# A change to a kernel

A Trainium2 kernel in raw Bass. Each change is traced through the code before it is run; then its result is given, and at the end why.

## The inputs

From the reference program:

~~~python
D_MODEL = 2048
BATCH = 1
SEQ = 256
DEPTH = 1
DEC_BATCH = 8
DEC_SEQ = 1
PAST_LEN = 256
PAGE_SIZE = 128
MIX_WIDTH = D_MODEL
ATT_WIDTH = MIX_WIDTH // 2
CONV_WIDTH = MIX_WIDTH - ATT_WIDTH
V_DIM = 128
N_ATT_HEADS = ATT_WIDTH // V_DIM
QK_HALF = V_DIM // 2
QK_DIM = 2 * QK_HALF
CONV_K = 3
N_GROUPS = 4
EXPERTS_PER_GROUP = 8
N_EXPERTS = N_GROUPS * EXPERTS_PER_GROUP
TOP_K = 2
D_EXPERT = D_MODEL // 4
MOE_BLOCK = 128
Q_BLOCK = 128
EPS = 1e-6
IN_COLS = 3 * ATT_WIDTH + 3 * CONV_WIDTH
kernel_name = "hybrid_diffattn_shortconv_hiermoe_step"
_drawn_inputs = setup_inputs
def setup_inputs(seed: int = 0) -> dict:
    key = jax.random.key(seed)
    ks = jax.random.split(key, 26)
    f32 = jnp.float32
    def nrm(k, shape, scale):
        return jax.random.normal(k, shape, f32) * scale
    n_pages = PAST_LEN // PAGE_SIZE
    n_used = DEC_BATCH * n_pages
    n_pool = n_used + max(1, n_used // 4)
    page_table = jax.random.permutation(ks[5], n_pool)[:n_used].reshape(DEC_BATCH, n_pages).astype(jnp.int32)
    return {
        "x_prompt": nrm(ks[0], (BATCH, SEQ, D_MODEL), 1.0),
        "x_sample": nrm(ks[1], (DEC_BATCH, DEC_SEQ, D_MODEL), 1.0),
        "cache_k": nrm(ks[2], (DEPTH, n_pool, PAGE_SIZE, N_ATT_HEADS, QK_DIM), 1.0),
        "cache_v": nrm(ks[3], (DEPTH, n_pool, PAGE_SIZE, N_ATT_HEADS, V_DIM), 1.0),
        "state_conv": nrm(ks[4], (DEPTH, DEC_BATCH, CONV_K - 1, CONV_WIDTH), 1.0),
        "page_table": page_table,
        "norm_mix": 1.0 + nrm(ks[6], (DEPTH, D_MODEL), 0.02),
        "w_in": nrm(ks[7], (DEPTH, D_MODEL, IN_COLS), D_MODEL ** -0.5),
        "g_q": 1.0 + nrm(ks[8], (DEPTH, QK_HALF), 0.02),
        "g_k": 1.0 + nrm(ks[9], (DEPTH, QK_HALF), 0.02),
        "lam_q1": nrm(ks[10], (DEPTH, QK_HALF), 0.1),
        "lam_k1": nrm(ks[11], (DEPTH, QK_HALF), 0.1),
        "lam_q2": nrm(ks[12], (DEPTH, QK_HALF), 0.1),
        "lam_k2": nrm(ks[13], (DEPTH, QK_HALF), 0.1),
        "g_sub": 1.0 + nrm(ks[14], (DEPTH, V_DIM), 0.02),
        "conv_w": nrm(ks[15], (DEPTH, CONV_K, CONV_WIDTH), CONV_K ** -0.5),
        "w_out": nrm(ks[16], (DEPTH, MIX_WIDTH, D_MODEL), MIX_WIDTH ** -0.5),
        "norm_ffn": 1.0 + nrm(ks[17], (DEPTH, D_MODEL), 0.02),
        "w_router_group": nrm(ks[18], (DEPTH, D_MODEL, N_GROUPS), D_MODEL ** -0.5),
        "b_router_group": nrm(ks[19], (DEPTH, N_GROUPS), 0.01),
        "w_router_expert": nrm(ks[20], (DEPTH, D_MODEL, N_EXPERTS), D_MODEL ** -0.5),
        "b_router_expert": nrm(ks[21], (DEPTH, N_EXPERTS), 0.01),
        "w_gate": nrm(ks[22], (DEPTH, N_EXPERTS, D_MODEL, D_EXPERT), D_MODEL ** -0.5),
        "w_up": nrm(ks[23], (DEPTH, N_EXPERTS, D_MODEL, D_EXPERT), D_MODEL ** -0.5),
        "w_down": nrm(ks[24], (DEPTH, N_EXPERTS, D_EXPERT, D_MODEL), D_EXPERT ** -0.5),
    }
def setup_inputs(seed=0):
    import zlib
    import numpy as np
    out = dict(_drawn_inputs(seed))
    spreads = {}
    factors = {'g_q': 3.228,
     'lam_q1': 5.193,
     'g_sub': 8.403,
     'b_router_group': 4.504,
     'b_router_expert': 26.83,
     'norm_ffn': 4.018}
    for name, (base, spread) in spreads.items():
        noise = np.random.default_rng([zlib.crc32(name.encode()), seed]).standard_normal(out[name].shape)
        drawn = base * np.exp(spread * noise) if base else spread * noise
        out[name] = __import__('jax').numpy.asarray(drawn.astype(out[name].dtype))
    for name, factor in factors.items():
        out[name] = (out[name] * factor).astype(out[name].dtype)
    return out
~~~

## The kernel

This version passes the check below. Parts that the changes do not touch are left out, as marked.

~~~python
from contextlib import ExitStack
import concourse.bass as bass
from concourse import mybir
F32 = mybir.dt.float32
I32 = mybir.dt.int32
ALU = mybir.AluOpType
ACT = mybir.ActivationFunctionType
AX = mybir.AxisListType
P = 128
D = 2048
KT = D // P
SEQ = 256
NB = 8
T = SEQ + NB
TT = 3
H = 8
HD = 128
HALF = HD // 2
ATT = H * HD
CONV = D - ATT
CT = CONV // P
PAST = 256
PAGE = 128
NPG = PAST // PAGE
GROUPS = 4
EPG = 8
NE = GROUPS * EPG
F = D // 4
FC = F // P
EPS = 1e-6
LAM_INIT = 0.8 - 0.6
FAR = -1e30
SLOTS = 8
UNIT = 4096
UC = UNIT // KT
TPU = UC // P
EG = 4
C = P // EG
NG = NE // EG
PASS_SLOTS = NE * C
MAXPASS = -(-T // C)
UPE = 6
UPG = UPE * EG
RG = 8
RE = RG + NE
FRONT = ([("q", u) for u in range(4)] + [("k", u) for u in range(4)] + [("v", u) for u in range(4)]
# ... lines 47 to 51 left out
NFRONT = len(FRONT)
COLUMN = {"q": 0, "k": ATT, "v": 2 * ATT, "B": 3 * ATT, "C": 3 * ATT + CONV, "X": 3 * ATT + 2 * CONV}
TILES = ([("q", h) for h in range(H)] + [("k", h) for h in range(H)] + [("v", h) for h in range(H)]
         + [(c, i) for i in range(CT) for c in "CXB"] + [("W", j) for j in range(KT)])
TILE_AT = {t: n for n, t in enumerate(TILES)}
BCX = 3 * H
PAGES_AT = [3, 3, 3, 3, 4, 0, 0, 0]
PAGES_BY = [sum(PAGES_AT[:i]) for i in range(CT + 1)]
NPAGES = NB * NPG
NIN = BCX + 3 * CT
HEAD0 = 2 * H + 2
SAMPLE0 = HEAD0 + 3 * H
PPU = 4
CONSTS = [("ident", P), ("ones", P), ("eps", 1), ("slope", 1), ("neg_c1", 1), ("c0", 1), ("kth", MAXPASS), ("token", NB),
          ("fold", C), ("blk", P), ("sel", H * NB), ("dist", SEQ), ("kpos", PAST)]
CONST_AT, _n = {}, 0
for _name, _w in CONSTS:
    CONST_AT[_name] = (_n, _n + _w)
    _n += _w
NCONST = _n
NFIRST = CONST_AT["fold"][0]
LATE = [("iota", P), ("tri", P), ("group", NE), ("pad", 512 - 2 * P - NE)]
# ... lines 74 to 77 left out
SLOPES = [2.0 ** (-8.0 * (h + 1) / H) for h in range(H)]
STEPS = [(t, j) for j in range(EG) for t in (0, 2, 1)]
NSTEPS = len(STEPS)
STEP_AT = {s: n for n, s in enumerate(STEPS)}
# ... lines 82 to 85 left out
NADDS = _n
MIX_BANKS = {s: (4, 5, 6, 7) for s in STEPS}
MIX_BANKS.update({(2, j): (2,) for j in range(EG)})
MIX_BANKS[(1, EG - 1)] = (0, 1, 3, 4)
Y_ORDER = [(0, g) for g in range(4)] + [(1, g) for g in range(4)] + [(2, 0), (2, 1), None, (2, 2), (2, 3)]
Y_BANKS = (4, 1, 2, 0)
NY = 12
# ... lines 93 to 95 left out
    def __init__(self, eng, sem):
        self.eng, self.sem, self.n, self.base = eng, sem, 0, 0
    def add(self, ins):
        ins.then_inc(self.sem, 1)
        self.n += 1
    def wait(self):
        self.eng.wait_ge(self.sem, self.base + self.n)
    def do(self, ins):
        self.add(ins)
        self.wait()
def build(nc, ins, outs):
    ctx = ExitStack()
    with ctx:
        def sb(name, shape, dt=F32):
            return ctx.enter_context(nc.sbuf_tensor(name, shape, dt))
        def sem(name):
            return ctx.enter_context(nc.semaphore(name))
# ... lines 113 to 121 left out
        xT_dram = nc.dram_tensor("xT_scratch", [P, KT, T], F32).ap()
        qrows_dram = nc.dram_tensor("qrows_scratch", [NB, ATT], F32).ap()
        bank = [ctx.enter_context(nc.psum_tensor(f"bank{i}", [P, 512], F32)) for i in range(8)]
        def const(name):
            a, b = CONST_AT[name]
            return consts[:, a:b]
        late0 = CONST_AT["dist"][0]
        def late(name):
            a, b = LATE_AT[name]
            return consts[:, late0 + a:late0 + b]
# ... lines 132 to 157 left out
        def piece(n):
            o[0] += n
            return small[:, o[0] - n:o[0]]
# ... lines 161 to 181 left out
        sqjunk = ring[:, SLOTS - 2, 0:D]
        spread = ring[:, SLOTS - 2, D:D + TT * P].rearrange("p (t c) -> p t c", t=TT)
        rstdB = ring[:, SLOTS - 3, D:D + T]
        sqjunk2 = ring[:, SLOTS - 3, 0:P]
        token_sums = ring[:, SLOTS - 3, P:P + NB]
        cold = ring[:, SLOTS - 3, 2 * P:3 * P]
        xs16 = xa[:, 2, 0:P]
# ... lines 189 to 215 left out
        def rt(n):
            o[0] += n
            return scratch[:, o[0] - n:o[0]].rearrange("p (t e) -> p t e", t=TT)
        def flat(n):
            o[0] += n
            return scratch[:, o[0] - n:o[0]]
# ... lines 222 to 229 left out
        both = both4[:, 0:TT * NE].rearrange("p (t e) -> p t e", t=TT)
# ... lines 231 to 253 left out
        raw_T = sem("raw_T")
# ... lines 255 to 257 left out
        spread_ready = sem("spread_ready")
        factors = sem("factors")
        factors_ready = sem("factors_ready")
        xT_copied = sem("xT_copied")
        xT_dve = sem("xT_dve")
        token_ready = sem("token_ready")
        token_summed = sem("token_summed")
        token_rooted = sem("token_rooted")
        xT_stored = sem("xT_stored")
        xT_in = [sem("xT_in0"), sem("xT_in1")]
# ... lines 268 to 356 left out
        def slot_of(n):
            return n % SLOTS
# ... lines 359 to 363 left out
        def arrived(eng, unit):
            s, value = front_at[unit]
            eng.wait_ge(slot_full[s], value)
        def used_wait(eng, n):
            kind, u = FRONT[n]
            if kind == "KP":
                eng.wait_ge(page_sum, PPU * (u + 1))
            elif kind == "QB":
                eng.wait_ge(page_mul, 8 * (u + 1))
            elif kind == "VP":
                eng.wait_ge(s_pv, u + 1)
            else:
                eng.wait_ge(tile_done, TILE_AT[(kind, TPU * u + TPU - 1)] + 1)
# ... lines 377 to 423 left out
            def stream_unit(g, j, i, s):
                half = i % 2
                src = (wg, wu, wd)[i // 2][bass.ds(g, 1), :, j, half * UNIT:(half + 1) * UNIT].rearrange("o p n -> p (o n)")
                sp.dma_start(ring[:, s, :], src).then_inc(slot_full[s], 16)
            def expert_used(m, it):
                j, i = divmod(m, UPE)
                if i in (0, 2):
                    sp.wait_ge(unit_used, it * (2 * EG) + (2 * j + i // 2 + 1))
                else:
                    sp.wait_ge({1: g_done, 3: u_done, 4: down_half, 5: down_done}[i], it * EG + (j + 1))
            def group(g, it):
                for j in range(EG):
                    for i in range(UPE):
                        m = j * UPE + i
                        s = slot_of(NFRONT + m)
                        expert_used(m - SLOTS, it)
                        stream_unit(g, j, i, s)
# ... lines 441 to 451 left out
            npass = sp.value_load(npass_sb[0:1, 0:1], min_val=1, max_val=MAXPASS)
            with sp.If(npass > 1):
                with sp.Fori(1, npass) as r:
                    with sp.Fori(0, NG) as g:
                        group(g, r * NG + g)
            with sp.Else():
                pass
            y = outs["y_prompt"].rearrange("o (t p) d -> (o t) p d", p=P)
            every = npass * (NG * NADDS)
            last = EG - 1
            def added(step, n):
                sp.wait_ge(mix_added, every + (ADDS_BY[step] + n))
            for t in range(2):
                for n in range(4):
                    added((t, last), n - 3)
                    cols = slice(512 * n, 512 * n + 512)
                    sp.dma_start(y[t][:, cols], xa[:, t, cols]).then_inc(y_stored, 16)
            sp.wait_ge(y_stored, 192)
            sp.wait_ge(state_stored, 16)
            sp.wait_ge(stored[0], STORED[0] + 16)
            sp.wait_ge(stored[1], STORED[1] + 16 * NB)
        @block.tensor
        def _(pe):
            pe.wait_ge(cold_zero, 1)
            for _ in range(10):
                pe.matmul(bank[7][:, 0:P], cold, cold, start=True, stop=True)
            pe.wait_ge(consts_in, 16)
            for t in range(2):
                pe.wait_ge(x_in[t], 16)
                for g in range(4):
                    if t == 1 and g == 3:
                        pe.wait_ge(xT_dve, 1)
                    for kk in range(4):
                        k = 4 * g + kk
                        m = pe.transpose(bank[(X0_BANKS, X1_BANKS)[t][g]][:, kk * P:(kk + 1) * P], xa[:, t, k * P:(k + 1) * P], ident)
                    m.then_inc(h_T, 1)
            pe.wait_ge(raw_in, 64)
            nr = 3 * CT + 2 * KT
            pe.transpose(bank[7][:, 0:nr], rawrows[0:nr, 0:P], ident[0:nr, 0:nr])
            pe.transpose(bank[7][:, P:2 * P], rawrows[:, P:2 * P], ident)
            pe.wait_ge(x_in[2], 16)
            pe.transpose(bank[7][:, 2 * P:3 * P], xs16, ident).then_inc(raw_T, 1)
            pe.wait_ge(spread_ready, 1)
            pe.wait_ge(xT_dve, 2)
            pe.matmul(bank[4][:, 0:P], const("ones"), spread[:, 0, :], start=True, stop=True).then_inc(factors, 1)
            pe.wait_ge(spread_ready, 2)
            pe.wait_ge(xT_dve, 3)
            pe.matmul(bank[5][:, 0:P], const("ones"), spread[:, 1, :], start=True, stop=True).then_inc(factors, 1)
            pe.wait_ge(token_ready, 1)
            pe.wait_ge(xT_dve, 4)
            pe.matmul(bank[6][:, 0:NB], const("ones"), token_sums, start=True, stop=True).then_inc(token_summed, 1)
            def bank_free(n):
                if n < 3:
                    pe.wait_ge(xT_copied, 1 + n)
                    return
                kind, i = TILES[n - 3]
                s, value = {"q": (qk_ready, i + 1), "k": (qk_ready, H + i + 1), "v": (v_copied, i + 1),
                            "C": (c_copied, i + 1), "X": (u_ready, i + 1), "B": (conv_ready, i + 1),
                            "W": (y_copied, i + 1)}[kind]
                pe.wait_ge(s, value)
            def tile(n):
                kind, i = TILES[n]
                unit = (kind, i // TPU)
                if n == 0:
                    pe.wait_ge(w0_half, 16)
                else:
                    arrived(pe, unit)
                bank_free(n)
                w = ring[:, front_at[unit][0], :].rearrange("p (k c) -> p k c", k=KT)
                order = range(KT)
                src = hT
                if kind == "W":
                    order = [*range(H, KT), *range(H)]
                    src = cat
                for n_k, k in enumerate(order):
                    if n == 0:
                        pe.wait_ge(h_ready, k + 1)
                    if n == 0 and k == KT // 2:
                        arrived(pe, unit)
                    if kind == "W" and n_k == 0 and i == 0:
                        pe.wait_ge(conv_ready, CT)
                    if kind == "W" and n_k == H and i == 0:
                        pe.wait_ge(o_ready, H + 1)
                    m = pe.matmul(bank[n % 3][:, 0:T], w[:, k, (i % TPU) * P:(i % TPU + 1) * P], src[:, k, :],
                                  start=n_k == 0, stop=n_k == KT - 1)
                m.then_inc(tile_done, 1)
            def half_sums(t):
                pe.wait_ge(squared, t + 1)
                if t == 0:
                    pe.wait_ge(consts2_in, 16)
                if t >= 1:
                    pe.wait_ge(rooted, t)
                pe.matmul(bank[3][:, 0:T], const("blk"), sq[t % 2], start=True, stop=True).then_inc(summed, 1)
            def rows(t):
                src = qkT[:, t, :] if t < 2 * H else vT[t % 2]
                if t < 2 * H:
                    pe.wait_ge(qk_ready, t + 1)
                else:
                    pe.wait_ge(v_copied, t - 2 * H + 1)
                if t >= 1:
                    pe.wait_ge(rows_out, t)
                if t >= H:
                    for i in range(2):
                        pe.transpose(bank[4][:, i * P:i * P + P], src[:, i * P:i * P + P], ident)
                pe.transpose(bank[4][0:NB, 2 * P:3 * P], src[:, SEQ:T], ident).then_inc(rows_T, 1)
            def head_sums(h):
                pe.wait_ge(o_squared, h + 1)
                if h >= 1:
                    pe.wait_ge(o_rooted, h)
                pe.matmul(bank[3][:, 0:SEQ], const("ones"), osq, start=True, stop=True).then_inc(o_summed, 1)
            def head_scores(h):
                pe.wait_ge(qk_ready, H + h + 1)
                if h >= 1:
                    pe.wait_ge(biased, h)
                for q0, q1, b0 in ((P, SEQ, 0), (0, P, SEQ)):
                    for c in range(2):
                        half = slice(c * HALF, (c + 1) * HALF)
                        m = pe.matmul(bank[5 + c][:, b0:b0 + q1], qkT[half, h, q0:q1], qkT[half, H + h, 0:q1],
                                      start=True, stop=True)
                m.then_inc(scores, 1)
            def head_turn(h):
                pe.wait_ge(diffed, h + 1)
                if h >= 1:
                    pe.wait_ge(o_ready, h)
                pe.transpose(bank[7][:, 0:P], diff[:, 2 * P:3 * P], ident)
                pe.transpose(bank[7][:, P:2 * P], diff[:, 0:P], ident)
                pe.transpose(bank[7][:, 2 * P:3 * P], diff[:, P:2 * P], ident).then_inc(diff_T, 1)
            def head_pv(h):
                pe.wait_ge(diffT_copied, h + 1)
                pe.wait_ge(v_rows, h + 1)
                pe.matmul(bank[7][:, 0:SEQ], vrow[:, 0, h * HD:(h + 1) * HD], diffT[:, 0:SEQ], start=True, stop=False)
                pe.matmul(bank[7][:, P:SEQ], vrow[:, 1, h * HD:(h + 1) * HD], diffT[:, SEQ:SEQ + P],
                          start=False, stop=True).then_inc(pv, 1)
            def sample_rows():
                pe.wait_ge(page_sum, NPAGES)
                pe.wait_ge(biased, H)
                for g in range(NPG):
                    pe.transpose(bank[5][:, g * PAGE:(g + 1) * PAGE],
                                 keysc[:, g, :, :, :].rearrange("p c h b -> p (c h b)"), ident)
                pe.wait_ge(self_ready, 1)
                pe.matmul(bank[6][:, 0:1], selfqk, const("ones")[:, 0:1], start=True, stop=True).then_inc(s_T, 1)
            def sample_keys():
                pe.wait_ge(s_probs, 1)
                for g in range(NPG):
                    pe.matmul(bank[6][:, g * H * NB:(g + 1) * H * NB], rowsc[:, g * PAGE:(g + 1) * PAGE], const("sel"),
                              start=True, stop=True)
                pe.matmul(bank[6][:, 2 * H * NB:3 * H * NB], const("ones"), selfsel, start=True, stop=True).then_inc(s_pair, 1)
            def sample_pv():
                pe.wait_ge(s_pair_copied, 2)
# ... lines 601 to 613 left out
            def sample_pick():
                pe.wait_ge(s_pv_copied, 2)
                pe.wait_ge(o_rooted, H)
                pick = ident.rearrange("p (j r h) -> p h r j", j=4, h=H)
                for h in range(H):
                    m = pe.matmul(bank[3][:, h * NB:(h + 1) * NB], pvrows[:, h * HD:(h + 1) * HD],
                                  pick[:, h, 0:2, :], start=True, stop=True)
                m.then_inc(s_picked, 1)
            def sample_sums():
                pe.wait_ge(o_squared, H + 1)
                pe.matmul(bank[4][:, 0:H * NB], const("ones"), osq[:, 0:H * NB], start=True, stop=True).then_inc(o_summed, 1)
            for n in range(NIN):
                tile(n)
# ... lines 627 to 647 left out
            def router_products(j):
                pe.wait_ge(y_copied, j + 1)
                if j == 0:
                    pe.wait_ge(wr_ready, 1)
                    pe.wait_ge(s_whole, 1)
                to = (bank[6][0:RE, 0:T], bank[7][64:64 + RE, 0:T])[j % 2]
                pe.matmul(to, wrv[:, j, :], yT[:, j, :], start=j < 2, stop=j >= KT - 2, skip_group_check=True
                          ).then_inc(router, 1)
            turned = [0]
            def y_turn(at):
                t, g = at
                n = P if t < 2 else NB
                to = bank[Y_BANKS[turned[0] % 4]]
                if turned[0] == 0:
                    pe.wait_ge(o_rooted, H + 1)
                if turned[0] >= 4:
                    pe.wait_ge(h2_ready, turned[0] - 3)
                for k in range(4):
                    m = pe.transpose(to[0:n, k * P:(k + 1) * P], yT[:, 4 * g + k, t * P:t * P + n], ident)
                m.then_inc(y_T, 1)
                turned[0] += 1
# ... lines 669 to 673 left out
            def keep_busy(n):
                for _ in range(n):
                    pe.matmul(bank[7][:, 0:P], ident, ident, start=True, stop=True)
# ... lines 677 to 679 left out
            for t in range(TT):
                n = P if t < 2 else NB
                m = pe.matmul(bank[3][0:n, P + t:P + t + 1], sacc[:, t * P:t * P + n], const("ones")[:, 0:1], start=True, stop=True)
            m.then_inc(sums2, 1)
            pe.wait_ge(logits_copied, 1)
# ... lines 685 to 689 left out
            for at in Y_ORDER:
# ... lines 691 to 697 left out
                pe.wait_ge(assigned, 2)
                pe.matmul(bank[3][:, NE:(TT + 1) * NE], const("ones"), before_.rearrange("p t e -> p (t e)"), start=False, stop=True,
                          skip_group_check=True).then_inc(ranked, 1)
            def gather(j, it):
# ... lines 702 to 721 left out
            def turn_rows(e, parts=range(4)):
                if parts[0] == 0:
                    pe.wait_ge(xrow_copied, e)
                for m_ in parts:
                    m = pe.transpose(bank[5][:, m_ * P:(m_ + 1) * P], xrow[:, m_ * P:(m_ + 1) * P], ident)
                if parts[-1] == 3:
                    m.then_inc(xe_T, 1)
# ... lines 729 to 737 left out
                    def weights(j, i):
                        m = j * UPE + i
                        s = slot_of(NFRONT + m)
                        before = sum(slot_of(NFRONT + x) == s for x in range(m + 1))
                        pe.wait_ge(slot_full[s], it * (16 * UPG // SLOTS) + (front_total[s] + 16 * before))
                        return ring[:, s, :]
                    def unit_products(j, b, i):
                        w = weights(j, 2 * b + i).rearrange("p (k f) -> p k f", f=F)
                        for x in range(8):
                            k, c = 8 * i + x, x % 4
                            m = pe.matmul(bank[b][c * C:(c + 1) * C, :], xeT[j % 2][:, (k % 4) * 4 + k // 4, :], w[:, x, :],
                                          start=i == 0 and x < 4, stop=i == 1 and x >= 4, skip_group_check=True)
                        m.then_inc((unit_used, (g_done, u_done)[b])[i], 1)
                    def fold(e):
                        pe.wait_ge(g_copied, e + 1)
                        pe.wait_ge(u_copied, e + 1)
                        pe.matmul(bank[3][0:C, :], const("fold"), g_sb, start=True, stop=True, skip_group_check=True)
                        pe.matmul(bank[3][C:2 * C, :], const("fold"), u_sb, start=True, stop=True, skip_group_check=True
                                  ).then_inc(folded, 1)
                    def turn_hidden(e):
                        for c in range(FC):
                            m = pe.transpose(bank[3][:, c * C:(c + 1) * C], hidden[:, c::FC], ident[C:2 * C, C:2 * C])
                        m.then_inc(hidden_T, 1)
                    def down(j, i):
                        w = weights(j, 4 + i).rearrange("p (c d) -> p c d", c=FC // 2)
                        for c in range(FC // 2):
                            for n in range(4):
                                m = pe.matmul(bank[2][n * C:(n + 1) * C, :], actT[:, i * FC // 2 + c, :], w[:, c, n * 512:(n + 1) * 512],
                                              start=i == 0 and c == 0, stop=i == 1 and c == FC // 2 - 1, skip_group_check=True)
                        m.then_inc((down_half, down_done)[i], 1)
                    def adds_done(step, n=0):
                        pe.wait_ge(mix_added, it * NADDS + (NADDS + ADDS_BY[step] + n))
# ... lines 770 to 782 left out
                    def turn_gate(j):
                        for t in range(TT):
                            for c in range(4):
                                m = pe.matmul(bank[5][c * C:(c + 1) * C, t * P:(t + 1) * P], gate[:, t, j * C:(j + 1) * C], ident,
                                              start=True, stop=True, skip_group_check=True)
                        m.then_inc(gate_T, 1)
# ... lines 789 to 817 left out
                        turn_rows(e + 2, (0, 1, 2))
                        pe.wait_ge(hidden_ready, e + 1)
                        turn_rows(e + 2, (3,))
                        turn_hidden(e)
                        pe.wait_ge(act_ready, e + 1)
                        if j >= 1:
                            adds_done((2, j - 1))
                        down(j, 0)
                        down(j, 1)
                    pe.wait_ge(ye_copied, it * EG + EG)
                    pe.wait_ge(xe_ready, it * EG + (EG + 1))
                    for t in (0, 2, 1):
                        mix((t, EG - 1))
        @block.scalar
        def _(act):
            A = nc.scalar.activation
            act.dma_start(consts[:, 0:NFIRST], ins["consts"][:, 0:NFIRST]).then_inc(consts_in, 16)
            act.wait_ge(zeroed, 1)
            A(nmax[:, 1:2], nmax[:, 0:1], ACT.Sqrt)
            act.dma_start(xs16, ins["x_sample"].rearrange("b o (k c) -> (b o k) c", c=P)).then_inc(x_in[2], 16)
            for part, src in ((rawrows[3 * CT + KT:3 * CT + 2 * KT, 0:P], ins["norm_mix"].rearrange("l (k p) -> (l k) p", p=P)),
                              (rawrows[3 * CT:3 * CT + KT, 0:P], ins["norm_ffn"].rearrange("l (k p) -> (l k) p", p=P)),
                              (rawrows[0:3 * CT, 0:P], ins["conv_w"].rearrange("l j (i p) -> (l j i) p", p=P)),
                              (rawrows[:, P:2 * P], ins["state_conv"].rearrange("l b j (i p) -> (l b j i) p", p=P))):
                act.dma_start(part, src).then_inc(raw_in, 16)
            act.wait_ge(x_in[0], 16)
            A(sqjunk, xa[:, 0, :], ACT.Square, accum_out=ssum[:, 0:1]).then_inc(sums1, 1)
            act.wait_ge(consts_in, 16)
            act.wait_ge(sums1, 1)
            A(srstd[:, 0:1], ssum[:, 0:1], ACT.Sqrt, bias=const("eps"), scale=1.0 / D).then_inc(sqrt1, 1)
            act.wait_ge(x_in[1], 16)
            A(sqjunk4, xa[:, 1, D // 2:], ACT.Square, accum_out=ssum[:, 3:4]).then_inc(sums1, 1)
            act.wait_ge(x_in[2], 16)
            A(sqjunk2, xs16, ACT.Square, accum_out=ssum[:, 2:3]).then_inc(sums1, 1)
            def copy_x1(g):
                act.wait_ge(h_T, 5 + g)
                A(cat[:, 4 * g:4 * g + 4, P:SEQ], bank[X1_BANKS[g]].rearrange("p (k c) -> p k c", k=4), ACT.Copy
                  ).then_inc(xT_copied, 1)
            act.wait_ge(sums1_dve, 2)
            A(srstd[:, 1:2], ssum[:, 1:2], ACT.Sqrt, bias=const("eps"), scale=1.0 / D).then_inc(sqrt1, 1)
            copy_x1(0)
            act.wait_ge(raw_T, 1)
            A(rawT, bank[7][:, 0:3 * CT + 2 * KT], ACT.Copy)
            A(cat[:, :, SEQ:T], bank[7][:, 2 * P:3 * P].rearrange("p (b k) -> p k b", k=KT), ACT.Copy).then_inc(raw_copied, 1)
            act.wait_ge(token_summed, 1)
            A(rstdB[:, SEQ:T], bank[6][:, 0:NB], ACT.Sqrt, bias=const("eps"), scale=1.0 / D).then_inc(token_rooted, 1)
            copy_x1(1)
            copy_x1(2)
            copy_x1(3)
            A(prevT, bank[7][:, P:2 * P], ACT.Copy).then_inc(raw_copied, 1)
            n_vecs = [0]
            def vec(dst, src):
                act.dma_start(dst, src).then_inc(vecs_in, 16)
                n_vecs[0] += 1
            for i, name in enumerate(("lam_q1", "lam_k1", "lam_q2", "lam_k2")):
                vec(lamraw[:, i * HALF:(i + 1) * HALF], ins[name].partition_broadcast(P).rearrange("p l d -> p (l d)"))
            for c in range(2):
                vec(gqk[c * HALF:(c + 1) * HALF, 0:1], ins["g_q"].rearrange("l (d o) -> (l d) o", o=1))
                vec(gqk[c * HALF:(c + 1) * HALF, 1:2], ins["g_k"].rearrange("l (d o) -> (l d) o", o=1))
            vec(gsub[:, 0:1], ins["g_sub"].rearrange("l (d o) -> (l d) o", o=1))
            vec(gffn, ins["norm_ffn"].rearrange("l (p k) -> (l p) k", k=KT))
            assert n_vecs[0] == VECS
            act.wait_ge(xT_copied, 4)
            act.wait_ge(raw_copied, 2)
            act.wait_ge(xT_dve, 4)
            act.dma_start(xT_dram, cat[:, :, :]).then_inc(xT_stored, 16)
            act.wait_ge(act_step, 1)
            A(lamv[:, 0:2], lamv[:, 0:2], ACT.Exp).then_inc(act_step, 1)
            n_stored = [0, 0]
            def square(t):
                act.wait_ge(tile_done, t + 1)
                if t >= 2:
                    act.wait_ge(summed, t - 1)
                A(sq[t % 2], bank[t % 3][:, 0:T], ACT.Square).then_inc(squared, 1)
            def root(t):
                act.wait_ge(summed, t + 1)
                if t >= 2:
                    act.wait_ge(qk_ready, t - 1)
                A(rstd[t % 2], bank[3][:, 0:T], ACT.Sqrt, bias=const("eps")).then_inc(rooted, 1)
            def copy_v(h):
                t = 2 * H + h
                act.wait_ge(tile_done, t + 1)
                if h >= 2:
                    act.wait_ge(rows_T, t - 1)
                A(vT[t % 2], bank[t % 3][:, 0:T], ACT.Copy)
                A(vTs[:, h * NB:(h + 1) * NB], bank[t % 3][:, SEQ:T], ACT.Copy).then_inc(v_copied, 1)
            def rows_outgoing(t):
                stage, s = kvstage[t % 2], stored[t % 2]
                cols = slice((t % H) * HD, (t % H + 1) * HD)
                act.wait_ge(rows_T, t + 1)
                if t < H:
# ... lines 909 to 933 left out
                n_stored[t % 2] += 32
            def head_root(h, cols=SEQ):
                act.wait_ge(o_summed, h + 1)
                if h >= 1:
                    act.wait_ge(o_ready, h)
                A(ord_[:, 0:cols], bank[3 if h < H else 4][:, 0:cols], ACT.Sqrt, bias=const("eps"), scale=1.0 / HD).then_inc(o_rooted, 1)
            for n in range(NIN):
                if n < 2 * H:
# ... lines 942 to 957 left out
                if stage == 0 and 0 <= h < H:
                    act.wait_ge(biased, h + 1)
                    for x in range(4):
                        a, b = ((0, 256), (256, 512), (512, 640), (640, 768))[x]
                        A(prob[:, a:b], prob[:, a:b], ACT.Exp, bias=nmax[:, x:x + 1], accum_out=esum[:, x:x + 1]).then_inc(exped, 1)
                if stage == 1 and 0 <= h < H:
                    act.wait_ge(diff_T, h + 1)
                    A(diffT, bank[7][:, 0:3 * P], ACT.Copy).then_inc(diffT_copied, 1)
                if stage == 2 and 0 <= h < H:
                    act.wait_ge(pv, h + 1)
                    A(osq, bank[7][:, 0:SEQ], ACT.Square).then_inc(o_squared, 1)
                if n == SAMPLE0:
                    act.wait_ge(s_biased, 1)
                    A(rowsc, rowsc, ACT.Exp, bias=nmax[:, 0:1], accum_out=esum[:, 0:1]).then_inc(s_exped, 1)
                if n == SAMPLE0 + 3:
                    act.wait_ge(s_whole, 1)
# ... lines 974 to 994 left out
            act.wait_ge(sums2, 1)
            A(rms[:, 0:2], bank[3][:, P:P + 2], ACT.Sqrt, bias=const("eps"), scale=1.0 / D).then_inc(rms_ready, 1)
            A(rms[0:NB, 2:3], bank[3][0:NB, P + 2:P + 3], ACT.Sqrt, bias=const("eps")[0:NB, :], scale=1.0 / D).then_inc(rms_ready, 1)
            n_turned = 0
            for at in Y_ORDER:
# ... lines 1000 to 1007 left out
            def copy_rows(e, first=False):
                act.wait_ge(gathered, e)
                if not first:
                    act.wait_ge(xe_T, e - 1)
                A(xrow, bank[4][:, :], ACT.Copy).then_inc(xrow_copied, 1)
# ... lines 1013 to 1028 left out
                        e = it * EG + j
                        act.wait_ge(g_done, e + 1)
                        A(g_sb, bank[0][:, :], ACT.Copy).then_inc(g_copied, 1)
                        def copy_gate():
                            act.wait_ge(gate_T, e + 1)
                            act.wait_ge(mixed, it * NSTEPS + (NSTEPS + (STEP_AT[(1, j - 1)] + 1 if j else 0)))
                            A(gateT, bank[5][:, 0:TT * P].rearrange("p (t s) -> p t s", t=TT), ACT.Copy).then_inc(gateT_copied, 1)
                        if j >= 1:
                            copy_gate()
                        copy_rows(e + 2)
                        act.wait_ge(folded, e + 1)
                        A(hidden, bank[3][0:C, :], ACT.Silu).then_inc(silu_done, 1)
                        if j == 0:
                            copy_gate()
                        act.wait_ge(down_done, e + 1)
                        A(ye, bank[2][:, :], ACT.Copy).then_inc(ye_copied, 1)
            act.wait_ge(mix_added, npass * (NG * NADDS) + ADDS_BY[(2, EG - 1)])
            for n in range(4):
                act.dma_start(outs["y_sample"].rearrange("b o d -> b (o d)")[:, n * 512:(n + 1) * 512],
                              xa[n * C:n * C + NB, 2, 0:512]).then_inc(y_stored, 16)
        @block.vector
        def _(dve):
            V = nc.vector
            st = Steps(dve, dve_step)
            def copy_x0(g):
                dve.wait_ge(h_T, g + 1)
                V.tensor_copy(cat[:, 4 * g:4 * g + 4, 0:P], bank[X0_BANKS[g]].rearrange("p (k c) -> p k c", k=4)).then_inc(xT_dve, 1)
            copy_x0(0)
            copy_x0(1)
            dve.wait_ge(x_in[1], 16)
            V.tensor_tensor_reduce(sqjunk3, xa[:, 1, 0:D // 2], xa[:, 1, 0:D // 2], 1.0, 0.0, ALU.mult, ALU.add, ssum[:, 1:2]
                                   ).then_inc(sums1_dve, 1)
            dve.wait_ge(sqrt1, 1)
            st.do(V.reciprocal(srstd[:, 0:1], srstd[:, 0:1]))
            V.tensor_scalar(spread[:, 0, :], ident, srstd[:, 0:1], None, ALU.mult).then_inc(spread_ready, 1)
            dve.wait_ge(sums1_dve, 1)
            dve.wait_ge(sums1, 2)
            V.tensor_tensor(ssum[:, 1:2], ssum[:, 1:2], ssum[:, 3:4], ALU.add).then_inc(sums1_dve, 1)
            copy_x0(2)
            dve.wait_ge(sums1, 3)
            V.tensor_scalar(token_sums, const("token"), ssum[:, 2:3], None, ALU.mult).then_inc(token_ready, 1)
            dve.wait_ge(sqrt1, 2)
            st.do(V.reciprocal(srstd[:, 1:2], srstd[:, 1:2]))
            V.tensor_scalar(spread[:, 1, :], ident, srstd[:, 1:2], None, ALU.mult).then_inc(spread_ready, 1)
            copy_x0(3)
            dve.wait_ge(factors, 1)
            V.tensor_copy(rstdB[:, 0:P], bank[4][:, 0:P]).then_inc(factors_ready, 1)
            dve.wait_ge(factors, 2)
            V.tensor_copy(rstdB[:, P:SEQ], bank[5][:, 0:P]).then_inc(factors_ready, 1)
            dve.wait_ge(token_rooted, 1)
            V.reciprocal(rstdB[:, SEQ:T], rstdB[:, SEQ:T]).then_inc(factors_ready, 1)
            dve.wait_ge(factors_ready, 3)
            dve.wait_ge(raw_copied, 1)
            dve.wait_ge(xT_dve, 4)
            for k in range(KT):
                if k % 4 == 0:
                    dve.wait_ge(xT_copied, 1 + k // 4)
                V.scalar_tensor_tensor(hT[:, k, :], cat[:, k, :], gmix[:, k:k + 1], rstdB, ALU.mult, ALU.mult).then_inc(h_ready, 1)
            dve.wait_ge(vecs_in, VECS * 16)
            for i in range(2):
                st.do(V.tensor_tensor_reduce(lamprod, lamraw[:, 2 * i * HALF:(2 * i + 1) * HALF],
                                             lamraw[:, (2 * i + 1) * HALF:(2 * i + 2) * HALF], 1.0, 0.0,
                                             ALU.mult, ALU.add, lamv[:, i:i + 1]))
            V.tensor_scalar(gqk[:, 0:1], gqk[:, 0:1], HALF ** -0.5, None, ALU.mult).then_inc(act_step, 1)
            st.add(V.tensor_scalar(gsub[:, 1:2], gsub[:, 0:1], 1.0 - LAM_INIT, None, ALU.mult))
            dve.wait_ge(act_step, 2)
            st.do(V.tensor_tensor(lamv[:, 2:3], lamv[:, 0:1], lamv[:, 1:2], ALU.subtract))
            st.do(V.tensor_scalar(lamv[:, 2:3], lamv[:, 2:3], LAM_INIT, None, ALU.add))
            st.do(V.tensor_scalar(lamv[:, 3:4], lamv[:, 2:3], -1.0, None, ALU.mult))
            st.do(V.tensor_tensor(lamv[:, 0:1], lamv[:, 2:3], const("neg_c1"), ALU.mult))
            st.do(V.tensor_tensor(lamv[:, 0:1], lamv[:, 0:1], const("c0"), ALU.add))
            def normalise(t):
                r = rstd[t % 2]
                dve.wait_ge(rooted, t + 1)
                st.do(V.reciprocal(r, r))
                V.scalar_tensor_tensor(qkT[:, t, :], bank[t % 3][:, 0:T], gqk[:, t // H:t // H + 1], r,
                                       ALU.mult, ALU.mult).then_inc(qk_ready, 1)
            prev = prevT.rearrange("p (b j i) -> p b j i", b=NB, j=2)
            out = stash.rearrange("p (r i) -> p r i", i=CT)
            def page(j):
                b, g = divmod(j, NPG)
                dve.wait_ge(page_mul, j + 1)
                s, _ = front_at[("KP", j // PPU)]
                src = ring[:, s, (j % PPU) * ATT:(j % PPU + 1) * ATT].rearrange("p (h c d) -> p h c d", h=H, c=2)
                V.tensor_reduce(keysc[:, g, :, :, b].rearrange("p c h -> p h c"), src, AX.X, ALU.add).then_inc(page_sum, 1)
            def head_out(h):
                dve.wait_ge(o_rooted, h + 1)
                st.do(V.reciprocal(ord_, ord_))
                V.scalar_tensor_tensor(cat[:, h, 0:SEQ], bank[7][:, 0:SEQ], gsub[:, 1:2], ord_, ALU.mult, ALU.mult
                                       ).then_inc(o_ready, 1)
            def bias_scores(i):
                dve.wait_ge(scores, i + 1)
                if i == 0:
                    dve.wait_ge(consts2_in, 16)
                for c in range(2):
                    st.add(V.scalar_tensor_tensor(prob[:, c * SEQ:(c + 1) * SEQ], const("dist"), SLOPES[i],
                                                  bank[5 + c][:, 0:SEQ], ALU.mult, ALU.add))
                for c in range(2):
                    st.add(V.scalar_tensor_tensor(prob[:, 512 + c * P:512 + (c + 1) * P], const("dist")[:, P:2 * P], SLOPES[i],
                                                  bank[5 + c][:, SEQ:SEQ + P], ALU.mult, ALU.add))
                st.wait()
                st.do(V.tensor_reduce(nmax[:, 0:2], prob[:, 0:512].rearrange("p (c k) -> p c k", c=2), AX.X, ALU.max, negate=True))
                V.tensor_reduce(nmax[:, 2:4], prob[:, 512:768].rearrange("p (c k) -> p c k", c=2), AX.X, ALU.max, negate=True
                                ).then_inc(biased, 1)
            def difference(i):
                dve.wait_ge(exped, 4 * (i + 1))
                if i >= 1:
                    dve.wait_ge(diff_T, i)
                st.do(V.reciprocal(rsum, esum))
                st.do(V.tensor_scalar(rsum[:, 1:2], rsum[:, 1:2], lamv[:, 3:4], None, ALU.mult))
                st.do(V.tensor_scalar(rsum[:, 3:4], rsum[:, 3:4], lamv[:, 3:4], None, ALU.mult))
                st.add(V.tensor_scalar(diff[:, 0:256], prob[:, 0:256], rsum[:, 0:1], None, ALU.mult))
                st.do(V.tensor_scalar(diff[:, 256:384], prob[:, 512:640], rsum[:, 2:3], None, ALU.mult))
                st.add(V.scalar_tensor_tensor(diff[:, 0:256], prob[:, 256:512], rsum[:, 1:2], diff[:, 0:256], ALU.mult, ALU.add))
                V.scalar_tensor_tensor(diff[:, 256:384], prob[:, 640:768], rsum[:, 3:4], diff[:, 256:384], ALU.mult, ALU.add
                                       ).then_inc(diffed, 1)
            def conv_input(i):
# ... lines 1146 to 1150 left out
                tap = [convwT[:, j * CT + i:j * CT + i + 1] for j in range(3)]
                st.add(V.tensor_scalar(conv[:, 0:SEQ], upad[:, 0:SEQ], tap[0], None, ALU.mult))
                st.do(V.tensor_scalar(conv[:, SEQ:T], prev[:, :, 0, i], tap[0], None, ALU.mult))
                st.add(V.scalar_tensor_tensor(conv[:, 0:SEQ], upad[:, 1:SEQ + 1], tap[1], conv[:, 0:SEQ], ALU.mult, ALU.add))
                st.do(V.scalar_tensor_tensor(conv[:, SEQ:T], prev[:, :, 1, i], tap[1], conv[:, SEQ:T], ALU.mult, ALU.add))
                st.do(V.scalar_tensor_tensor(conv, upad[:, 2:T + 2], tap[2], conv, ALU.mult, ALU.add))
                st.add(V.tensor_copy(out[:, :, i], upad[:, SEQ:T + 2]))
            def conv_output(i):
                n = BCX + 3 * i + 2
                dve.wait_ge(tile_done, n + 1)
                if i == 3:
                    for x in range(2):
                        dve.wait_ge(stored[x], STORED[x])
                V.tensor_tensor(cat[:, CT + i, :], conv, bank[n % 3][:, 0:T], ALU.mult).then_inc(conv_ready, 1)
            def self_scores():
                st.do(V.memset(selfqk, 0.0))
                for c in range(2):
                    q = slice(c * HALF, (c + 1) * HALF)
                    ins_ = V.tensor_tensor(selfqk[q, c * H * NB:(c + 1) * H * NB].rearrange("p (h b) -> p h b", h=H),
                                           qkT[q, 0:H, SEQ:T], qkT[q, H:2 * H, SEQ:T], ALU.mult)
                    if c == 0:
                        st.do(ins_)
                    else:
                        ins_.then_inc(self_ready, 1)
            def sample_max():
                dve.wait_ge(s_T, 1)
                st.add(V.scalar_tensor_tensor(rowsc[:, 0:PAST], const("kpos"), const("slope"), bank[5][:, 0:PAST], ALU.mult, ALU.add))
                st.do(V.tensor_copy(rowsc[:, PAST:PAST + 1], bank[6][:, 0:1]))
                V.tensor_reduce(nmax[:, 0:1], rowsc, AX.X, ALU.max, negate=True).then_inc(s_biased, 1)
                dve.wait_ge(s_exped, 1)
                st.do(V.reciprocal(rsum[:, 0:1], esum[:, 0:1]))
                st.do(V.tensor_tensor(rsum[:, 0:1], rsum[:, 0:1], lamv[:, 0:1], ALU.mult))
                st.do(V.tensor_scalar(rowsc, rowsc, rsum[:, 0:1], None, ALU.mult))
                V.tensor_scalar(selfsel, const("sel"), rowsc[:, PAST:PAST + 1], None, ALU.mult).then_inc(s_probs, 1)
                st.do(V.memset(pairw, 0.0))
            def sample_weights():
                dve.wait_ge(s_pair, 1)
                st.add(V.tensor_tensor(selfsel, bank[6][:, 2 * H * NB:3 * H * NB], vTs, ALU.mult))
                w = bank[6][:, 0:2 * H * NB].rearrange("p (g h b) -> p g h b", g=NPG, h=H)
                for r in range(2):
                    V.tensor_copy(pairw[:, :, 4 * r:4 * r + 4, r * H:(r + 1) * H].rearrange("p g b h -> p g h b"),
                                  w[:, :, :, 4 * r:4 * r + 4]).then_inc(s_pair_copied, 1)
            def sample_copy():
                for x in range(2):
                    dve.wait_ge(stored[x], STORED[x])
                dve.wait_ge(s_pv, NB // 2)
                for half in range(2):
                    V.tensor_copy(pvrows[:, half * 512:(half + 1) * 512], bank[4 + half][:, :]).then_inc(s_pv_copied, 1)
            def sample_whole():
                dve.wait_ge(s_picked, 1)
                st.wait()
                V.tensor_tensor(osamp[:, 0:H * NB], selfsel, bank[3][:, 0:H * NB], ALU.add).then_inc(s_whole, 1)
# ... lines 1203 to 1237 left out
            st.do(V.reciprocal(ord_[:, 0:H * NB], ord_[:, 0:H * NB]))
            V.scalar_tensor_tensor(cat[:, 0:H, SEQ:T], osamp.rearrange("p (h b) -> p h b", h=H), gsub[:, 1:2],
                                   ord_[:, 0:H * NB].rearrange("p (h b) -> p h b", h=H), ALU.mult, ALU.mult).then_inc(o_ready, 1)
            dve.wait_ge(s_whole, 1)
# ... lines 1242 to 1244 left out
            def add_squares(j):
                dve.wait_ge(y_squared, j + 1)
                if j >= 2:
                    dve.wait_ge(sq_added, j - 1)
                V.tensor_tensor(sacc, sacc, sqy[j % 2], ALU.add).then_inc(sq_added, 1)
# ... lines 1250 to 1263 left out
            def rows_of(x, n):
                return x.unsqueeze(1).to_broadcast([P, TT, n])
# ... lines 1266 to 1276 left out
            def top(x, best, idx):
                for t in range(TT):
                    st.add(V.max(best[:, t, :], x[:, t, :]))
                st.wait()
                for t in range(TT):
                    st.add(V.max_index(idx[:, t, :], best[:, t, :], x[:, t, :]))
                st.wait()
# ... lines 1284 to 1321 left out
            def select(a, b, each):
                for t in range(TT):
                    st.add(V.tensor_scalar(second[t][:, a:b], iota[:, a:b], pos2[:, t:t + 1], None, ALU.is_equal))
                    st.do(V.tensor_scalar(sel[:, t, a:b], iota[:, a:b], pos1[:, t:t + 1], srstd[:, t:t + 1], ALU.is_equal, ALU.mult))
                    ins_ = V.scalar_tensor_tensor(sel[:, t, a:b], second[t][:, a:b], srstd[:, t:t + 1], sel[:, t, a:b],
                                                  ALU.mult, ALU.add)
                    if each or t == TT - 1:
                        ins_.then_inc(sel_ready, 1)
                    else:
                        st.add(ins_)
            def gain(e, j):
                dve.wait_ge(xe_T, e)
                V.tensor_tensor(xeT[j % 2].rearrange("p (m c) s -> p m c s", m=4),
                                bank[5][:, :].rearrange("p (m c s) -> p m c s", m=4, c=4),
                                gffn.rearrange("p (c m) -> p m c", c=4).unsqueeze(3).to_broadcast([P, 4, 4, C]), ALU.mult
                                ).then_inc(xe_ready, 1)
# ... lines 1338 to 1371 left out
                    def mix_adds(step):
                        t, j = step
                        to = MIX_BANKS[step]
                        dve.wait_ge(mixed, it * NSTEPS + (NSTEPS + STEP_AT[step] + 1))
                        if t == 2:
                            V.tensor_tensor(xa[:, 2, 0:512], xa[:, 2, 0:512], bank[to[0]][:, :], ALU.add).then_inc(mix_added, 1)
                            return
                        for n in range(4):
                            cols = slice(n * 512, (n + 1) * 512)
                            V.tensor_tensor(xa[:, t, cols], xa[:, t, cols], bank[to[n]][:, :], ALU.add).then_inc(mix_added, 1)
# ... lines 1382 to 1402 left out
        def _(pool):
            G = nc.gpsimd
# ... lines 1405 to 1408 left out
            def multiply_page(j):
                b = j // NPG
                if j % PPU == 0:
                    arrived(pool, ("KP", j // PPU))
                if b % 4 == 0 and j % NPG == 0:
                    arrived(pool, ("QB", b // 4))
                s, _ = front_at[("KP", j // PPU)]
                sq_, _ = front_at[("QB", b // 4)]
                kp = ring[:, s, (j % PPU) * ATT:(j % PPU + 1) * ATT]
                G.tensor_tensor(kp, kp, ring[:, sq_, (b % 4) * ATT:(b % 4 + 1) * ATT], ALU.mult).then_inc(page_mul, 1)
# ... lines 1419 to 1446 left out
VECS = 10
STORED = (32 * H, 32 * H)
LOOP_STEPS = (2 * TT - 1) + 1 + (3 * TT - 1)
def _constants():
    import numpy as np
    c = np.zeros((P, NCONST), np.float32)
    def put(name, x):
        a, b = CONST_AT[name]
        c[:, a:b] = x
    r = np.arange(P)
    put("ident", np.eye(P))
    put("ones", 1.0)
    put("fold", np.tile(np.eye(C), (EG, 1)))
    put("blk", np.kron(np.eye(2), np.ones((HALF, HALF))) / HALF)
    put("sel", np.tile(np.eye(H * NB), (2, 1)))
    back = P + r[:, None] - np.arange(SEQ)[None, :]
    put("dist", np.where(back >= 0, -back, FAR))
    put("kpos", np.arange(PAST)[None, :] - PAST)
    put("slope", np.tile(np.repeat(SLOPES, NB), 2)[:, None])
    put("neg_c1", -(r >= HALF)[:, None].astype(np.float32))
    put("c0", (r < HALF)[:, None])
    put("token", np.kron(np.eye(NB), np.ones((KT, 1))))
    put("kth", C * np.arange(MAXPASS)[None, :])
    put("eps", EPS)
    late = np.zeros((P, 512), np.float32)
    def put_late(name, x):
        a, b = LATE_AT[name]
        late[:, a:b] = x
# ... lines 1475 to 1478 left out
_OUTS = [("y_prompt", (1, SEQ, D)), ("y_sample", (NB, 1, D)), ("k_prompt", (1, 1, SEQ, H, HD)),
         ("v_prompt", (1, 1, SEQ, H, HD)), ("conv_prompt", (1, 1, 2, CONV)), ("k_sample", (1, NB, 1, H, HD)),
         ("v_sample", (1, NB, 1, H, HD)), ("conv_sample", (1, NB, 2, CONV))]
def kernel(**inputs):
    import numpy as np
    import concourse.bacc as bacc
    from concourse.bass_utils import run_bass_kernel_spmd
    nc = bacc.Bacc("TRN2", target_bir_lowering=False, num_devices=1)
    arrays = {name: np.ascontiguousarray(a) for name, a in {**inputs, **_constants()}.items()}
    ins = {name: nc.dram_tensor(f"in_{name}", a.shape, mybir.dt.from_np(a.dtype), kind="ExternalInput").ap()
           for name, a in arrays.items()}
    outs = {name: nc.dram_tensor(f"out_{name}", shape, F32, kind="ExternalOutput").ap() for name, shape in _OUTS}
    build(nc, ins, outs)
    r = run_bass_kernel_spmd(nc, [{f"in_{name}": a for name, a in arrays.items()}], core_ids=[0])
    return tuple(r.results[0][f"out_{name}"] for name, _ in _OUTS)
~~~

## The check

Each version is built for the chip and then run in the instruction-level simulator with its race detector on. The run must end, and the outputs must be finite and agree with the reference within bounds. A version can fail by a data race, a semaphore race, a deadlock, NaN or inf, wrong values, a read of memory that it has not written, or a refusal by the build. The simulator fills memory that was never written with NaN and refuses most reads of bytes that still belong to an earlier tile. The race detector takes semaphore waits and drains, with what follows from them, as order. Queue order serves between TensorE's matmuls and transposes, except in the row-tile case below; on another engine it does not order a compute instruction's write after an earlier compute instruction's read, whatever the distance. It also counts as data races, when nothing orders them, two engines on one PSUM bank and 32-partition quadrant, reads included; two matmuls from different row tiles of one tiling mode into one bank and quadrant; and two Pool instructions in which different Q7 cores both read or both write the same 16 partitions, the cores being counted from each operand's start partition. A wait on an engine's compute instruction covers its earlier compute instructions. Most reads of SBUF or PSUM bytes last written under another tensor's name are refused, padding included.

## Change 1, to the kernel above

~~~diff
--- before.py
+++ after.py
@@ -494,12 +494,11 @@
             pe.wait_ge(spread_ready, 1)
             pe.wait_ge(xT_dve, 2)
             pe.matmul(bank[4][:, 0:P], const("ones"), spread[:, 0, :], start=True, stop=True).then_inc(factors, 1)
+            pe.wait_ge(token_ready, 1)
+            pe.wait_ge(xT_dve, 3)
+            pe.matmul(bank[5][:, 0:NB], const("ones"), token_sums, start=True, stop=True).then_inc(token_summed, 1)
             pe.wait_ge(spread_ready, 2)
-            pe.wait_ge(xT_dve, 3)
-            pe.matmul(bank[5][:, 0:P], const("ones"), spread[:, 1, :], start=True, stop=True).then_inc(factors, 1)
-            pe.wait_ge(token_ready, 1)
-            pe.wait_ge(xT_dve, 4)
-            pe.matmul(bank[6][:, 0:NB], const("ones"), token_sums, start=True, stop=True).then_inc(token_summed, 1)
+            pe.matmul(bank[4][:, P:2 * P], const("ones"), spread[:, 1, :], start=True, stop=True).then_inc(factors, 1)
             def bank_free(n):
                 if n < 3:
                     pe.wait_ge(xT_copied, 1 + n)
@@ -860,7 +859,7 @@
             A(rawT, bank[7][:, 0:3 * CT + 2 * KT], ACT.Copy)
             A(cat[:, :, SEQ:T], bank[7][:, 2 * P:3 * P].rearrange("p (b k) -> p k b", k=KT), ACT.Copy).then_inc(raw_copied, 1)
             act.wait_ge(token_summed, 1)
-            A(rstdB[:, SEQ:T], bank[6][:, 0:NB], ACT.Sqrt, bias=const("eps"), scale=1.0 / D).then_inc(token_rooted, 1)
+            A(rstdB[:, SEQ:T], bank[5][:, 0:NB], ACT.Sqrt, bias=const("eps"), scale=1.0 / D).then_inc(token_rooted, 1)
             copy_x1(1)
             copy_x1(2)
             copy_x1(3)
@@ -1071,10 +1070,8 @@
             st.do(V.reciprocal(srstd[:, 1:2], srstd[:, 1:2]))
             V.tensor_scalar(spread[:, 1, :], ident, srstd[:, 1:2], None, ALU.mult).then_inc(spread_ready, 1)
             copy_x0(3)
-            dve.wait_ge(factors, 1)
-            V.tensor_copy(rstdB[:, 0:P], bank[4][:, 0:P]).then_inc(factors_ready, 1)
             dve.wait_ge(factors, 2)
-            V.tensor_copy(rstdB[:, P:SEQ], bank[5][:, 0:P]).then_inc(factors_ready, 1)
+            V.tensor_copy(rstdB[:, 0:SEQ], bank[4][:, 0:SEQ]).then_inc(factors_ready, 2)
             dve.wait_ge(token_rooted, 1)
             V.reciprocal(rstdB[:, SEQ:T], rstdB[:, SEQ:T]).then_inc(factors_ready, 1)
             dve.wait_ge(factors_ready, 3)
~~~

### Trace

1. The diff, hunk by hunk.
- TensorE: the `token_sums` matmul moves to second place, writes `bank[5][:, 0:NB]` instead of bank 6, behind `token_ready` 1 and `xT_dve` 3. The `spread[:, 1, :]` matmul becomes third and writes `bank[4][:, P:2 * P]` instead of `bank[5][:, 0:P]`. `pe.wait_ge(xT_dve, 4)` is removed.
- ScalarE: the Sqrt into `rstdB[:, SEQ:T]` reads `bank[5][:, 0:NB]`.
- VectorE: two copies become one, `bank[4][:, 0:SEQ]` into `rstdB[:, 0:SEQ]`, behind `factors` 2, with `then_inc(factors_ready, 2)`; the wait on `factors` 1 goes.

2. What the `xT_dve` waits guard. `copy_x0(g)` reads `bank[X0_BANKS[g]]` and increments `xT_dve` to g+1. The definitions of `X0_BANKS` and `X1_BANKS` are left out. The printed pairing is: `xT_dve` 1 before the transposes of t=1, g=3; 2 before bank 4; 3 before bank 5; 4 before bank 6. After the change bank 4 is still written behind 2 and bank 5 still behind 3, so both pairings survive.

3. The removed wait on `xT_dve` 4. Does a later TensorE write meet `copy_x0(3)`'s PSUM read? Bank 6 is no longer written in the prologue. Next on TensorE is `tile(0)`, whose first matmul waits `h_ready` 1. That increment follows `dve.wait_ge(xT_dve, 4)` on VectorE. All later TensorE writes, `head_scores` into banks 5 and 6 among them, come after it. Closed by `pe.wait_ge(h_ready, k + 1)`.

4. Deadlock? The new TensorE order needs `spread_ready` 1, `xT_dve` 2, `token_ready` 1, `xT_dve` 3, `spread_ready` 2. VectorE issues: `copy_x0(0)`, `copy_x0(1)`, spread 0, `copy_x0(2)`, `token_sums`, spread 1, `copy_x0(3)`, then the `factors` wait. This is the same order TensorE now consumes. Those need `sqrt1` 1 and 2, `sums1` 2 and 3, all issued by ScalarE before `act.wait_ge(token_summed, 1)`. ScalarE's earlier waits on TensorE, `h_T` 5 and `raw_T` 1, come from TensorE instructions ahead of these matmuls. `token_rooted` follows `token_summed`, which no longer depends on spread 1. There is no cycle.

5. Bank 4, two matmuls with `start=True`. The Trainium skill, page PSUM, states that a first matmul clears the written-bits of the whole bank and leaves the data. Columns 0:128 keep the first product; columns 128:256 are overwritten by the second; nothing accumulates. Both use all 128 rows, so no row tiles are involved and queue order serves. Each output is 128 fp32 columns inside one bank.

6. Readers of bank 4. Earlier reader: the copy covered by `xT_dve` 2. The read after `factors` 1 is gone, so no engine reads the bank between the two matmuls. The new copy waits `factors` 2, which only both increments reach. The next writer is `rows(t)`, after `qk_ready`, downstream of `h_ready`, which follows `factors_ready` 3.

7. Values. `spread[:, t, :]` is `ident` times `srstd[:, t]`; ones-transposed times it puts token c's factor in column c on all partitions. Columns 0:128 hold tile 0 and 128:256 tile 1, which matches `rstdB[:, 0:P]` and `rstdB[:, P:SEQ]` before. Shapes are [128, 256] on both sides, all bytes written under bank 4's name. One PSUM input, fp32, is legal on VectorE.

8. Bank 5. TensorE writes columns 0:8 after `xT_dve` 3; ScalarE reads after `token_summed` 1. Does another engine touch the bank then? VectorE's copy from `bank[5][:, 0:P]` is removed, and its x0 read is already covered by `xT_dve` 3. `copy_x1` runs on ScalarE itself, and reads x data the passing code could not have overwritten in bank 5. The next TensorE write, `head_scores(0)`, comes after `h_ready`, which follows `token_rooted` through the reciprocal and `factors_ready` 3. Ordered.

9. Bank 6 and `copy_x0(3)`. ScalarE's Sqrt may now overlap that copy, but it reads bank 5 after `xT_dve` 3 while the copy reads the bank paired with value 4. Its SBUF write `rstdB[:, SEQ:T]` is disjoint from `cat[:, 12:16, 0:P]`. The store to `xT_dram` keeps its own `act.wait_ge(xT_dve, 4)`.

10. `factors_ready`. Increments are now 2 then 1, both from VectorE; the single printed wait is for 3, reachable only by both. A semaphore race is excluded. Is an increment of 2 on a compute instruction accepted? The Trainium skill's overview page gives 1 for compute semaphores and 16 for DMA; whether the builder refuses 2 it does not say. `then_inc` takes the value as an argument, and no printed line asserts on it. This stays an open risk, not a shown fault.

11. Weighing. No printed line yields a race, deadlock or wrong value. The riskiest new access is the second write into bank 4, closed by `dve.wait_ge(factors, 2)` with no reader in between. The residual risk is a refusal of the increment of 2. The version is expected to pass.

Verdict before the run: it passes the check (chance of passing: 85 in 100).

### Result

The version passed the check.

## Why change 1 passed

A near version failed with a data race:

~~~text
PsumBankConflict: PSUM bank conflict (core 0): Activation READ(bank7) and the earlier PE WRITE(bank7) both use PSUM bank 7, partitions 0-31, and nothing orders them: the earlier instruction is PE instruction #47 and engine Activation is only synchronized with PE instructions through #45.
Prior Instruction I-973 :  PE Matmult wait:S[token_ready]>=1 out=[dt.float32@bank7_set+384:[[512, 128], [1, 8]]] in=[dt.float32@ring_set+20608:[[32768, 128], [1, 8]], dt.float32@consts_set+128:[[1013, 128], [1, 128]]] start_tensor_calc=True stop_tensor_calc=True tile_size=(128, 128) tile_position=(0, 0)  update:S[token_summed]++1
[cut]
~~~

From that version to this one:

~~~diff
--- before.py
+++ after.py
@@ -496,8 +496,8 @@
             pe.matmul(bank[4][:, 0:P], const("ones"), spread[:, 0, :], start=True, stop=True).then_inc(factors, 1)
             pe.wait_ge(token_ready, 1)
-            pe.matmul(bank[7][:, 3 * P:3 * P + NB], const("ones"), token_sums, start=True, stop=True).then_inc(token_summed, 1)
+            pe.wait_ge(xT_dve, 3)
+            pe.matmul(bank[5][:, 0:NB], const("ones"), token_sums, start=True, stop=True).then_inc(token_summed, 1)
             pe.wait_ge(spread_ready, 2)
-            pe.wait_ge(xT_dve, 3)
-            pe.matmul(bank[5][:, 0:P], const("ones"), spread[:, 1, :], start=True, stop=True).then_inc(factors, 1)
+            pe.matmul(bank[4][:, P:2 * P], const("ones"), spread[:, 1, :], start=True, stop=True).then_inc(factors, 1)
             def bank_free(n):
                 if n < 3:
@@ -860,5 +860,5 @@
             A(cat[:, :, SEQ:T], bank[7][:, 2 * P:3 * P].rearrange("p (b k) -> p k b", k=KT), ACT.Copy).then_inc(raw_copied, 1)
             act.wait_ge(token_summed, 1)
-            A(rstdB[:, SEQ:T], bank[7][:, 3 * P:3 * P + NB], ACT.Sqrt, bias=const("eps"), scale=1.0 / D).then_inc(token_rooted, 1)
+            A(rstdB[:, SEQ:T], bank[5][:, 0:NB], ACT.Sqrt, bias=const("eps"), scale=1.0 / D).then_inc(token_rooted, 1)
             copy_x1(1)
             copy_x1(2)
@@ -1071,8 +1071,6 @@
             V.tensor_scalar(spread[:, 1, :], ident, srstd[:, 1:2], None, ALU.mult).then_inc(spread_ready, 1)
             copy_x0(3)
-            dve.wait_ge(factors, 1)
-            V.tensor_copy(rstdB[:, 0:P], bank[4][:, 0:P]).then_inc(factors_ready, 1)
             dve.wait_ge(factors, 2)
-            V.tensor_copy(rstdB[:, P:SEQ], bank[5][:, 0:P]).then_inc(factors_ready, 1)
+            V.tensor_copy(rstdB[:, 0:SEQ], bank[4][:, 0:SEQ]).then_inc(factors_ready, 2)
             dve.wait_ge(token_rooted, 1)
             V.reciprocal(rstdB[:, SEQ:T], rstdB[:, SEQ:T]).then_inc(factors_ready, 1)
~~~

The easiest place to break was the choice of PSUM bank for the `token_sums` matmul once it moved earlier. The rule, from the check and the Trainium skill's page PSUM, is that two engines on one bank and quadrant need a semaphore between them, even on disjoint columns.

The near version wrote `bank[7][:, 3 * P:3 * P + NB]`, the `bank7_set+384` of I-973. ScalarE reads bank 7 in `A(rawT, bank[7][:, 0:3 * CT + 2 * KT], ACT.Copy)` and in the copy into `cat[:, :, SEQ:T]`, behind `act.wait_ge(raw_T, 1)` alone. That wait covers the transpose of `xs16`, #45, while the token matmul is #47, two instructions later. The message does not print the reader; it is likely the `rawT` copy, the first of them. In the passing kernel those copies are safe because TensorE writes nothing into bank 7 until after `pe.wait_ge(h_ready, k + 1)`, which follows `dve.wait_ge(raw_copied, 1)`.

This version writes `bank[5][:, 0:NB]` behind `pe.wait_ge(xT_dve, 3)`, the wait that guarded bank 5 before. ScalarE reads it after `act.wait_ge(token_summed, 1)`. Bank 5 is free because the second factor moved to `bank[4][:, P:2 * P]`, and bank 4 is read once, after `dve.wait_ge(factors, 2)`, when both matmuls have finished.

The trace in hindsight. Steps 6 and 8 decided it: bank 4 is read only after `factors` 2, and bank 5 is written behind `xT_dve` 3 and read behind `token_summed` 1. Step 4's "the same order TensorE now consumes" holds only for the three matmul inputs: VectorE raises `xT_dve` 2 before `spread_ready` 1 and `xT_dve` 3 before `token_ready` 1, the reverse of TensorE's waits, which makes no cycle. Step 3's "Bank 6 is no longer written in the prologue" holds only for the removed matmul, since by the trace's own pairing the transposes of x still write the bank that `copy_x0(3)` reads. Steps 2, 3, 6, 8 and 9 rested on `X0_BANKS` and `X1_BANKS`, which are left out; the pairing of waits with banks was inferred. The result settles step 10's doubt for the build and the simulator: `then_inc(factors_ready, 2)` is accepted. Its behaviour on a chip is not run. The trace named no second fault.

To carry over. When a matmul output moves to another PSUM bank or earlier in TensorE's queue, list every ScalarE and VectorE access to that bank, disjoint columns included, and find the wait that puts each before or after the write.
